# A change to a kernel

A Trainium2 kernel in raw Bass. Each change is traced through the code before it is run; then its result is given, and at the end why.

## The inputs

From the reference program:

~~~python
D_MODEL = 2048
BATCH = 1
SEQ = 256
DEPTH = 2
N_MIXERS = 2
POOL_WINDOWS = (2, 4, 8, 16)
N_POOL_GROUPS = 4
POOL_GROUP_DIM = D_MODEL // N_POOL_GROUPS
ATTN_PATTERNS = ((128, 1), (512, 4), (2048, 16))
N_ATTN_GROUPS = 3
HEAD_DIM = 128
N_SLOTS = 8
GROUP_WIDTH = N_SLOTS * HEAD_DIM
QKV_WIDTH = 3 * N_ATTN_GROUPS * GROUP_WIDTH
BLOCK = 128
N_TOTAL_HEADS = N_ATTN_GROUPS * N_SLOTS
D_FF = 4 * D_MODEL
LN_EPS = 1e-5
DEEPNORM_ALPHA = (2 * DEPTH) ** 0.25
DEEPNORM_BETA = (8 * DEPTH) ** -0.25
N_POOL_LAYERS = (DEPTH + 1) // 2
N_ATTN_LAYERS = DEPTH // 2
DEPTH_2 = 1
MIX_WIDTH = D_MODEL
SSM_WIDTH = MIX_WIDTH // 2
SSM_GROUP = 16
SSM_GROUPS = SSM_WIDTH // SSM_GROUP
SSM_STATE = 64
DT_MIN = 1e-3
DT_MAX = 1e-1
QK_NOPE_DIM = 128
QK_ROPE_DIM = 64
V_HEAD_DIM = 128
MLA_WIDTH = MIX_WIDTH - SSM_WIDTH
MLA_HEADS = MLA_WIDTH // V_HEAD_DIM
Q_LORA_RANK = D_MODEL // 4
KV_LORA_RANK = D_MODEL // 8
ROPE_THETA = 10000.0
Q_BLOCK = 128
CONV_WIDTH = 3
RMS_EPS = 1e-6
def setup_inputs(seed=0):
    out = dict(first_inputs(seed))
    for name, value in second_inputs(seed + 1).items():
        if name != "x":
            out[name + "_2"] = value
    return out
def setup_inputs(seed=0):
    import zlib
    import numpy as np
    out = dict(_drawn_inputs(seed))
    spreads = {}
    factors = {'attn_norm_w_2': 3.322,
     'ssm_lambda_re_2': 200.0,
     'ssm_lambda_im_2': 32.088,
     'ssm_log_dt_2': 35.856,
     'ssm_b_re_2': 44.576,
     'ssm_b_im_2': 45.088,
     'ssm_c_re_2': 44.448,
     'ssm_c_im_2': 44.68,
     'ssm_b_glu_2': 3.357}
    for name, (base, spread) in spreads.items():
        noise = np.random.default_rng([zlib.crc32(name.encode()), seed]).standard_normal(out[name].shape)
        drawn = base * np.exp(spread * noise) if base else spread * noise
        out[name] = __import__('jax').numpy.asarray(drawn.astype(out[name].dtype))
    for name, factor in factors.items():
        out[name] = (out[name] * factor).astype(out[name].dtype)
    return out
~~~

## The kernel

This version passes the check below. Parts that the changes do not touch are left out, as marked.

~~~python
from contextlib import ExitStack
import concourse.bass as bass
from concourse import mybir
F32 = mybir.dt.float32
F32R = mybir.dt.float32r
I32 = mybir.dt.int32
ALU = mybir.AluOpType
ACT = mybir.ActivationFunctionType
AX = mybir.AxisListType
P = 128
T = 256
D = 2048
# ... lines 13 to 16 left out
SLOTS = 4
CW = 2048
# ... lines 19 to 36 left out
STAGES = (("pool_in", 4), ("pool_group", 1), ("pool_out", 4), ("mlp0", 32), ("attn", 24), ("attn_out", 2),
          ("mlp1", 32), ("mixer", 11), ("ffn", 33))
QUAD, N_QUADS = {}, 0
for _name, _n in STAGES:
    QUAD[_name] = N_QUADS
    N_QUADS += _n
BLOCK, _b = {}, 0
for _name, _n in (("pool_in", 4), ("pool_group", 4), ("mlp0", 16), ("mlp1", 16), ("proj", 4), ("ffn", 22)):
    BLOCK[_name] = _b
    _b += _n
UNITS, _u = {}, 4
for _name, _n in (("pool_out", 4), ("mlp0", 64), ("attn_out", 4), ("mlp1", 64), ("ffn", 44)):
    UNITS[_name] = _u
    _u += 2 * _n
TAIL, _t = {}, 0
for _name, _n in (("pool_out", 1), ("mlp0", 4), ("attn_out", 2), ("mlp1", 4), ("out_mla", 2), ("ffn", 4)):
    TAIL[_name] = _t
    _t += _n
# ... lines 55 to 60 stand in the diff
            ("mla_q_norm_w_2", 4), ("mla_kv_norm_w_2", 2), ("ssm_out_norm_w_2", 8), ("mla_out_norm_w_2", 8),
            ("ffn_conv_w_2", 3 * 2 * FF2 // P), ("ffn_conv_b_2", 2 * FF2 // P))
FEAT, N_FEAT = {}, 0
for _name, _n in FEATURES:
    FEAT[_name] = N_FEAT
    N_FEAT += _n
CONSTS = (("ident", P), ("causal", 384), ("slope", 24), ("twin", P),
          ("count", 4 * PAD), ("freq", 1), ("turns", 1), ("quarter", 1), ("right", 1), ("sign", 1), ("ln_eps", 1), ("rms_eps", 1))
# ... lines 69 to 72 left out
LO0, _l = {}, 0
for _name, _n in (("mix0", 8), ("mlp0", 8), ("mix1", 8), ("attn2", 8), ("q", 1), ("kv", 1), ("mla", 8), ("ffn2", 8)):
    LO0[_name] = _l
    _l += _n
TOKEN = {c: i for i, c in enumerate([("mix0", 0), ("mix0", 1), ("mlp0", 0), ("mlp0", 1), ("mix1", 0), ("mix1", 1), ("mlp1", 0), ("attn2", 0),
                                     ("mlp1", 1), ("attn2", 1), ("ffn2", 0), ("ffn2", 1), ("final", 0), ("final", 1)])}
VARIANCE = {c: i for i, c in enumerate(c for c in TOKEN if c[0] != "attn2")}
TURNED = {n: i for i, n in enumerate(("mix0", "mlp0", "mix1", "attn2", "ffn2"))}
GAIN = {"mix0": ("ln_mix_g", 0, "ln_mix_b", 0), "mlp0": ("ln_mlp_g", 0, "ln_mlp_b", 0), "mix1": ("ln_mix_g", DT, "ln_mix_b", DT),
        "attn2": ("attn_norm_w_2", 0, None, 0), "ffn2": ("ffn_norm_w_2", 0, None, 0)}
TURNED_IN = {n: ((0, 1, 2, 3), (4, 5, 6, 7)) for n in TURNED}
TURNED_IN["attn2"] = ((2, 3, 0, 1), (4, 5, 6, 7))
TURNED_IN["ffn2"] = ((0, 1, 4, 5), (2, 3, 6, 7))
ROWS = {n: i for i, n in enumerate(("mix0_g", "mix0_b", "mlp0_g", "mlp0_b", "mix1_g", "mix1_b", "mlp1_g", "mlp1_b", "final_g"))}
# ... lines 87 to 102 left out
PLACE = {c: (QUAD["mixer"] + i // SLOTS, i % SLOTS) for i, c in enumerate(MIXER)}
# ... lines 104 to 112 left out
    def settle(self):
        if self.it is None:
            self.eng.wait_ge(self.sem, self.n)
        else:
            self.eng.wait_ge(self.sem, self.it * self.per + self.n)
# ... lines 118 to 123 left out
def build(nc, x_t, x_rows, gain_rows, weights, ssm_compact, ssm_skip, features, consts, dist_table, ssm_lam, positions, out):
    with ExitStack() as ctx:
# ... lines 126 to 133 left out
        row_mv = sb("row_mv", [P, 2, 2])
        row_std = sb("row_std", [P, 2])
        row_rstd = sb("row_rstd", [P, 2])
# ... lines 137 to 156 left out
        whi = sb("whi", [P, SLOTS, CW], F32R)
        wlo = sb("wlo", [P, SLOTS, CW], F32R)
        resid = sb("resid", [P, 2, D])
# ... lines 160 to 163 left out
        xhi, xlo = x_pair[:, :, 0], x_pair[:, :, 1]
        x_in = at("x_in", 32, [P, DT, T])
        y_x = at("y_x", 48, [P, 4, 4, P])
        staged_at = {"mix0": 68, "mix1": 84, "attn2": 58, "ffn2": 72}
# ... lines 168 to 170 left out
        row_at = {"mix0_g": 40, "mix0_b": 60, "mlp0_g": 78, "mlp0_b": 78, "mix1_g": 40, "mix1_b": 60, "mlp1_g": 68, "mlp1_b": 76,
                  "final_g": 76}
        row = {n: at("row_" + n, k, [P, D]) for n, k in row_at.items()}
# ... lines 174 to 236 left out
        ps = ctx.enter_context(nc.psum_tensor("ps", [P, 8, 512], F32))
# ... lines 238 to 243 left out
        def wait_used(eng, q, s=SLOTS - 1):
            eng.wait_ge(chunk_used, q * SLOTS + (SLOTS + s + 1))
# ... lines 246 to 255 left out
        hi_ready, lo_ready, chunk_used = sem("hi_ready"), sem("lo_ready"), sem("chunk_used")
# ... lines 257 to 262 left out
        tail_done, tok_var, tok_std, tok_xc, tok_turned, tok_y, x_scaled, row_used = (
            sem(n) for n in ("tail_done", "tok_var", "tok_std", "tok_xc", "tok_turned", "tok_y", "x_scaled", "row_used"))
        rows_landed = {n: sem("rows_landed_" + n) for n in ("mix0", "mlp0", "mix1", "mlp1", "final")}
        rows_biased, rows_squared, first_rstd = sem("rows_biased"), sem("rows_squared"), sem("first_rstd")
# ... lines 267 to 270 left out
        rows_made, rows_staged, rows_turned = sem("rows_made"), sem("rows_staged"), sem("rows_turned")
# ... lines 272 to 275 left out
        norm_sq, norm_var, norm_std, norm_y, norm_hi, norm_lo = (
            sem(n) for n in ("norm_sq", "norm_var", "norm_std", "norm_y", "norm_hi", "norm_lo"))
# ... lines 278 to 308 left out
        def row_block(a, tt, nb):
            return a[:, tt, 512 * nb:512 * nb + 512]
# ... lines 311 to 324 left out
        def scan_steps(eng, step, tmp, first, n, j0, j1):
            pairs = slice(first, first + n)
# ... lines 327 to 329 left out
        def scan_levels(eng, step, tmp, first, n):
            pairs = slice(first, first + n)
# ... lines 332 to 335 left out
        def scan_carry(eng, step, tmp, first, n):
            m, pairs = ROUND - 1, slice(first, first + n)
# ... lines 338 to 350 left out
        def scan_shift(eng, step, first, n):
            pairs = slice(first, first + n)
# ... lines 353 to 362 left out
        def copy_y(op, hf, n, rest):
            a, k = n // 4, n % 4
            banks, tiles = (slice(4, 6), slice(0, 4)) if hf == 0 else (slice(6, 7), slice(4, 6)) if rest else (slice(7, 8), slice(6, 8))
# ... lines 366 to 370 left out
        def _(sp):
            def load(q, s, width=CW):
                sp.wait_ge(lo_ready, q * SLOTS + (s + 1))
                sp.dma_start(raw[:, s, 0:width],
                             weights[bass.ds(q * SLOTS + s, 1), :, 0:width].rearrange("a p c -> p (a c)")).then_inc(landed[s], 16)
            xv = x_t.rearrange("(n p) t -> p n t", p=P)
            def load_piece(p, s0, s1, landed_):
                c = slice(512 * p, 512 * p + 512)
# ... lines 379 to 397 left out
            def load_row(name):
                sp.dma_start(row[name][:], gain_rows[ROWS[name]].partition_broadcast(P)).then_inc(rows_landed[name[:-2]], 16)
            for p in range(3):
                sp.wait_ge(piece_lo, 4 * p + 4)
                c = slice(512 * p, 512 * p + 512)
# ... lines 403 to 410 left out
            sp.dma_start(resid[:], x_rows.rearrange("(a p) c -> p a c", p=P)).then_inc(resid_landed, 16)
            load_quads(3, QUAD["mlp0"] + 2)
# ... lines 413 to 416 left out
            load_quads(QUAD["mlp0"] + 2, QUAD["attn"])
# ... lines 418 to 425 left out
            load_quads(QUAD["attn_out"], QUAD["mlp1"] + 2)
# ... lines 427 to 429 left out
            load_row("mlp1_g")
            load_row("mlp1_b")
            load_quads(QUAD["mlp1"] + 2, QUAD["mixer"])
# ... lines 433 to 442 left out
            sp.wait_ge(norm_lo, LO0["attn2"] + 8)
# ... lines 444 to 455 left out
            load_quads(QUAD["ffn"], QUAD["ffn"] + 2)
            sp.wait_ge(norm_lo, LO0["ffn2"] + 8)
            load_row("final_g")
            load_quads(QUAD["ffn"] + 2, N_QUADS)
            ov = out.rearrange("(a p) c -> p a c", p=P)
            for h in range(2):
                c = slice(1024 * h, 1024 * h + 1024)
                sp.wait_ge(tok_y, 2 * h + 2)
                sp.dma_start(ov[:, 0, c], out_rows[:, 0, c]).then_inc(out_landed, 16)
            for nb in (1, 3):
                c = slice(512 * nb, 512 * nb + 512)
# ... lines 467 to 470 left out
        def _(act):
            step = Steps(act, act_steps)
            def hi1(q, s, width=CW):
                act.wait_ge(landed[s], q * 16 + 16)
                act.wait_ge(chunk_used, q * SLOTS + (s + 1))
                act.activation(whi[:, s, 0:width], raw[:, s, 0:width], ACT.Copy).then_inc(hi_ready, 1)
# ... lines 477 to 488 left out
            def norm_root(name):
                k = NORM[name]
                act.wait_ge(norm_lo, LO0[name])
                act.wait_ge(norm_var, k + 1)
                act.activation(std[:], norm_ps(name), ACT.Sqrt, scale=1.0 / (NORMS[k][1] * P), bias=ccol("rms_eps")).then_inc(norm_std, 1)
            def norm_high(name, dst_hi):
# ... lines 495 to 498 left out
                for p in range(PIECES[k]):
                    act.wait_ge(norm_y, t0 + p + 1)
                    act.activation(dst_hi[:, p * w:p * w + w, :], y[:, p * w:p * w + w, :], ACT.Copy).then_inc(norm_hi, 1)
            def row_sqrt(name, tt, eps):
                act.wait_ge(tok_var, VARIANCE[name, tt] + 1)
                act.activation(row_std[:, tt:tt + 1], row_mv[:, tt, 1:2], ACT.Sqrt, bias=ccol(eps)).then_inc(tok_std, 1)
            def x_piece(name, y, tt, p):
                n = 4 * tt + p
                gain, g0, bias, b0 = GAIN[name]
                if LO0[name] + n >= 4:
                    act.wait_ge(norm_lo, LO0[name] + max(0, n - 3))
                act.wait_ge(tok_turned, 8 * TURNED[name] + n + 1)
                for i in range(4):
                    k = 4 * p + i
                    o, turned_x = y[:, p, i, :], ps[:, TURNED_IN[name][tt][p], i * P:i * P + P]
                    if bias is None:
                        ins = act.activation(o, turned_x, ACT.Copy, scale=fcol(gain, g0 + k))
                    else:
                        ins = act.activation(o, turned_x, ACT.Identity, scale=fcol(gain, g0 + k), bias=fcol(bias, b0 + k))
                ins.then_inc(x_scaled, 1)
# ... lines 519 to 525 stand in the diff
                    row_sqrt(name, 0, eps)
                if none:
                    hi1(*PLACE["none", 0], MIXER_WIDTH["none"])
                hi1(q, 0, widths[0])
                if none:
                    x_piece(name, y, 0, 0)
                    hi1(q, 1, widths[1])
                else:
# ... lines 534 to 555 left out
            def table_out(j, last=False):
# ... lines 557 to 561 left out
                for i in range(STEP):
                    rows = slice(32 * i, 32 * i + 32)
# ... lines 564 to 616 left out
            def x_high(p):
                act.wait_ge(x_landed[p], 16)
                act.activation(xhi[:, 4 * p:4 * p + 4, :], x_in[:, 4 * p:4 * p + 4, :], ACT.Copy).then_inc(x_hi_ready, 1)
            x_high(0)
            for s in range(SLOTS):
                act.wait_ge(piece_landed[min(s, 2)], 16)
                act.activation(whi[:, s, 0:512], raw[:, s, 0:512], ACT.Copy).then_inc(piece_hi, 1)
# ... lines 624 to 626 left out
            for p in range(1, 4):
                x_high(p)
                c = slice(512 * p, 512 * p + 512)
                if p < 3:
                    act.wait_ge(piece_landed[p + 2], 16)
                for s in range(SLOTS):
                    if p == 3:
                        act.wait_ge(landed[s], 16)
                    act.activation(whi[:, s, c], raw[:, s, c], ACT.Copy).then_inc(piece_hi if p < 3 else hi_ready, 1)
# ... lines 636 to 642 left out
            def scale_resid(tt):
                act.wait_ge(resid_landed, 16)
                act.mul(resid[:, tt, :], resid[:, tt, :], ALPHA).then_inc(resid_ready, 1)
# ... lines 646 to 660 left out
            def mixed_high(g):
                grp = 3 - g
                act.wait_ge(block_free, 2 + BLOCK["pool_group"] + g + 1)
                act.activation(xhi[:, 4 * grp:4 * grp + 4, :], u_pad[:, g, :, PAD:PAD + T], ACT.Copy).then_inc(y_hi, 1)
# ... lines 665 to 702 left out
            tail("mix0", "ln_eps", y_x, QUAD["mlp0"])
            mlp("mlp0", True)
            tail("mlp0", "ln_eps", y_x, QUAD["attn"], ATTN_WIDTHS[0])
# ... lines 706 to 738 left out
                for s in range(SLOTS):
                    hi1(q + 3, s, ATTN_WIDTHS[0][s] if h < N_HEADS - 1 else CW)
            for h in range(N_HEADS):
                attn_head(h)
            exps(N_HEADS - 1)
            copy_turned(N_HEADS - 1)
            copy_head(N_HEADS - 1)
            hi4(QUAD["attn_out"] + 1)
# ... lines 747 to 753 stand in the diff
                act.activation(row_std[:, tt:tt + 1], row_square[:, tt:tt + 1], ACT.Sqrt, scale=1.0 / D, bias=ccol("rms_eps")).then_inc(tok_std, 1)
            row_sqrt("mlp1", 0, "ln_eps")
            hi1(QUAD["mixer"], 0)
            hi1(QUAD["mixer"], 1)
            row_squares(0)
            square_root(0)
            act.wait_ge(first_rstd, 1)
            for nb in range(4):
                act.activation(row_block(xn, 0, nb), row_block(resid, 0, nb), ACT.Copy, scale=row_rstd[:, 0:1]).then_inc(tok_xc, 1)
            x_piece("attn2", y_x, 0, 0)
            row_sqrt("mlp1", 1, "ln_eps")
            x_piece("attn2", y_x, 0, 1)
            hi1(QUAD["mixer"], 2)
            x_piece("attn2", y_x, 0, 2)
            row_squares(1)
            square_root(1)
            hi1(QUAD["mixer"], 3)
            x_piece("attn2", y_x, 0, 3)
            for p in range(4):
                x_piece("attn2", y_x, 1, p)
# ... lines 774 to 778 left out
            def copy_u(b):
                if b == 0:
                    act.wait_ge(rows_turned, 2 * ROWED["attn2"] + 2)
# ... lines 782 to 803 left out
            stage("attn2", 0)
            hi_mixer(4, 7)
            stage("attn2", 1)
# ... lines 807 to 874 left out
            def mla_high(h):
# ... lines 876 to 878 left out
                act.activation(mla_hi[:, h, :], mla_out[:, h, :], ACT.Copy, scale=fcol("mla_out_norm_w_2", h)).then_inc(norm_hi, 1)
# ... lines 880 to 924 left out
            tail("ffn2", "rms_eps", y_x, QUAD["ffn"], none=True)
            q0, b0, h0, n = QUAD["ffn"], BLOCK["ffn"], HIDDEN["ffn"], FF2 // HID
            def conv_first(g, half_):
                act.wait_ge(tile_summed, g * 8 + (WIDE["ffn"] + 4 * half_ + 4))
# ... lines 929 to 955 left out
            hi4_first("ffn2", q0 + 1)
# ... lines 957 to 965 left out
            for nb in (0, 2):
                o = row_block(out_rows, 1, nb)
                act.activation(o, o, ACT.Copy, scale=row_rstd[:, 1:2]).then_inc(final_scaled, 1)
# ... lines 969 to 973 left out
        def _(dve):
            step = Steps(dve, dve_steps)
            def lo1(q, s, width=CW):
                dve.wait_ge(hi_ready, q * SLOTS + (s + 1))
                dve.tensor_tensor(wlo[:, s, 0:width], raw[:, s, 0:width], whi[:, s, 0:width].bitcast(F32),
                                  ALU.subtract).then_inc(lo_ready, 1)
# ... lines 980 to 986 left out
            def norm(name, gain, src, dst_hi, dst_lo):
# ... lines 988 to 994 left out
                def lo(p):
                    dve.wait_ge(norm_hi, LO0[name] + p + 1)
                    a = slice(p * w, p * w + w)
                    dve.tensor_tensor(dst_lo[:, a, :], y[:, a, :], dst_hi[:, a, :].bitcast(F32), ALU.subtract).then_inc(norm_lo, 1)
# ... lines 999 to 1025 left out
            def close_stats(tt, rms):
# ... lines 1027 to 1034 left out
                ins.then_inc(tok_var, 1)
            def open_rstd(name, tt):
                dve.wait_ge(tok_std, TOKEN[name, tt] + 1)
                step(dve.reciprocal(row_rstd[:, tt:tt + 1], row_std[:, tt:tt + 1]))
                step.settle()
# ... lines 1040 to 1048 left out
            def x_low(name, y, tt, p):
                dve.wait_ge(norm_hi, LO0[name] + 4 * tt + p + 1)
                o = slice(4 * p, 4 * p + 4), slice(tt * P, tt * P + P)
                dve.tensor_tensor(xlo[:, o[0], o[1]], y[:, p], xhi[:, o[0], o[1]].bitcast(F32), ALU.subtract).then_inc(norm_lo, 1)
            def tail(name, last, sem_, base, y, q, widths=(CW,) * 4, none=False, scale=None):
                rms, n = GAIN[name][2] is None, len(last)
                def add_last(i):
                    nb, banks, place, _ = last[i]
                    wait_used(dve, *place)
# ... lines 1058 to 1114 left out
            def lo4_first(name, out_, q):
                for s in range(SLOTS):
                    lo1(q + 1, s)
                dve.wait_ge(rows_turned, 2 * ROWED[name] + 2)
# ... lines 1119 to 1144 left out
            dve.sem_inc(lo_ready, SLOTS)
# ... lines 1146 to 1169 left out
            def x_low_first(p):
                a = slice(4 * p, 4 * p + 4)
                dve.wait_ge(x_hi_ready, p + 1)
                dve.tensor_tensor(xlo[:, a, :], x_in[:, a, :], xhi[:, a, :].bitcast(F32), ALU.subtract).then_inc(x_lo_ready, 1)
            x_low_first(0)
            for s in range(SLOTS):
                dve.wait_ge(piece_hi, s + 1)
                dve.tensor_tensor(wlo[:, s, 0:512], raw[:, s, 0:512], whi[:, s, 0:512].bitcast(F32), ALU.subtract).then_inc(piece_lo, 1)
            lr, li, dt = lam[:, 0, :], lam[:, 1, :], par[:, 0, :]
            for p in range(1, 4):
                x_low_first(p)
                c = slice(512 * p, 512 * p + 512)
                for s in range(SLOTS):
                    if p < 3:
                        dve.wait_ge(piece_hi, 4 * p + s + 1)
                    else:
                        dve.wait_ge(hi_ready, s + 1)
                    dve.tensor_tensor(wlo[:, s, c], raw[:, s, c], whi[:, s, c].bitcast(F32),
                                      ALU.subtract).then_inc(piece_lo if p < 3 else lo_ready, 1)
                if p == 1:
# ... lines 1190 to 1192 left out
                    dve.sem_inc(angles_ready, 1)
# ... lines 1194 to 1196 left out
            dve.sem_inc(angles_ready, 1)
            reduce_angle(par[:, 3, :], par[:, 4, :], par[:, 5, :], 1.0 / TWO_PI, 0.25, TWO_PI / 4)
            dve.sem_inc(angles_ready, 1)
            lo1(2, 0)
# ... lines 1201 to 1253 left out
            def mixed_low(g):
                grp = 3 - g
                dve.wait_ge(y_hi, g + 1)
                dve.tensor_tensor(xlo[:, 4 * grp:4 * grp + 4, :], u_pad[:, g, :, PAD:PAD + T],
                                  xhi[:, 4 * grp:4 * grp + 4, :].bitcast(F32), ALU.subtract).then_inc(y_lo, 1)
                lo1(QUAD["pool_out"], g)
            g0 = QUAD["pool_group"]
            rope_angles()
            lo1(2, 1)
            pooled_mean(0)
            lo1(2, 2)
            pooled_low(0)
            reduce_angle(rope_wave[:], rope_angle, rope_tmp, ccol("turns"), ccol("quarter"), ccol("right"))
            dve.sem_inc(angles_ready, 1)
            lo1(2, 3)
            lo1(3, 0)
# ... lines 1270 to 1273 left out
            lo1(3, 1)
# ... lines 1275 to 1277 left out
            lo1(3, 2)
            pooled_low(1)
            factor_power(2)
            lo1(3, 3)
            factor_power(1)
            factor_power(0)
            lo1(g0, 0)
            step(dve.tensor_scalar(z_pow[:, 2], z_pow[:, 1], -1.0, None, ALU.mult))
            step.settle()
            dve.sem_inc(table_ready, 1)
            lo1(g0, 1)
            pooled_mean(2)
            lo1(g0, 2)
            pooled_low(2)
            lo1(g0, 3)
# ... lines 1293 to 1309 left out
            tail("mix0", [(3, (6, 7), (q + 3, 3), TAIL["pool_out"] + 1)], down_free, u + 6, y_x, QUAD["mlp0"])
            mlp("mlp0")
            tail("mlp0", mlp_tail("mlp0"), down_free, UNITS["mlp0"] + 120, y_x, QUAD["attn"], ATTN_WIDTHS[0])
# ... lines 1313 to 1338 left out
            def attn_head(h):
                q = h * 3 + QUAD["attn"]
                lo1(q + 1, 0)
                if h:
                    shift(h - 1)
                lo1(q + 1, 1)
                if h:
                    probs(h - 1)
                lo1(q + 1, 2)
                lo1(q + 1, 3)
                for n in range(4):
                    sum_qk(h, n)
                    lo1(q + 2, n, ATTN_WIDTHS[2][n])
                if h:
                    head_low(h - 1)
                for n in range(4, 6):
                    sum_qk(h, n)
                    lo1(q + 3, n - 4, ATTN_WIDTHS[0][n - 4] if h < N_HEADS - 1 else CW)
                for s in range(2, SLOTS):
                    lo1(q + 3, s, ATTN_WIDTHS[0][s] if h < N_HEADS - 1 else CW)
            attn_head(0)
            dve.wait_ge(dist_landed, 16)
            dve.wait_ge(rows_landed["mlp0"], 16)
            rescale_gain("mlp0", "mlp0_g", row_used)
            for h in range(1, N_HEADS - 1):
                attn_head(h)
            dve.wait_ge(rows_landed["mlp0"], 32)
# ... lines 1366 to 1369 left out
            head_low(N_HEADS - 1)
            q, u = QUAD["attn_out"], UNITS["attn_out"]
            lo1(q + 1, 0)
            lo1(q + 1, 1)
            for nb in range(2):
                wait_used(dve, q, nb + 2)
                add_block(nb, 2 * nb, down_free, 2, u + 2 * nb + 2)
                lo1(q + 1, nb + 2)
# ... lines 1378 to 1391 stand in the diff
            dve.wait_ge(rows_landed["mlp1"], 32)
            for i, (nb, banks, _, done) in enumerate(last):
# ... lines 1394 to 1401 stand in the diff
                if i == 1:
# ... lines 1403 to 1421 stand in the diff
            def steps_of(hf, j0, j1):
                scan_steps(dve, step, scan_tmp, 16 * hf, SCAN_DVE, j0, j1)
            def close_scan(hf):
                for s0 in range(0, SCAN_DVE, 6):
                    scan_carry(dve, step, scan_tmp, 16 * hf + s0, 6)
                scan_shift(dve, step, 16 * hf, SCAN_DVE)
                dve.sem_inc(scan_done, 1)
            def wave_k():
# ... lines 1430 to 1468 left out
            def gate_y(i):
                a = slice(2 * i, 2 * i + 2)
                dve.wait_ge(glu_sig, i + 1)
                dve.sem_inc(fill_free, 1)
# ... lines 1473 to 1483 left out
            def add_ssm(nb):
                wait_used(dve, *PLACE["out_ssm", 2 * nb + 1])
                for tt in range(2):
                    r = row_block(resid, tt, nb)
# ... lines 1488 to 1490 left out
            def mla_low(h):
                dve.wait_ge(norm_hi, LO0["mla"] + h + 1)
                dve.scalar_tensor_tensor(out=mla_lo[:, h, :], in0=mla_out[:, h, :], scalar=fcol("mla_out_norm_w_2", h),
                                         in1=mla_hi[:, h, :].bitcast(F32), op0=ALU.mult, op1=ALU.subtract).then_inc(norm_lo, 1)
# ... lines 1495 to 1562 left out
            for nb in range(2):
# ... lines 1564 to 1566 left out
                for tt in range(2):
                    r = row_block(resid, tt, nb)
# ... lines 1569 to 1576 left out
            tail("ffn2", last, fill_free, FILL["out_mla", 2], y_x, QUAD["ffn"], none=True, scale=mla_rstd)
            q0, h0, n = QUAD["ffn"], HIDDEN["ffn"], FF2 // HID
# ... lines 1579 to 1593 left out
            def group(g, q, q_up, adds, last=False):
# ... lines 1595 to 1597 left out
                lo1(q, 0)
# ... lines 1599 to 1602 left out
                for s in range(1, SLOTS):
                    sum_tile(value_sum, q_up, s, s)
                    lo1(q, s)
# ... lines 1606 to 1614 left out
                for s in range(SLOTS):
# ... lines 1616 to 1619 left out
                    lo1(q + 1, s)
# ... lines 1621 to 1632 left out
            def finish_first():
                open_rstd("final", 0)
                for nb in range(4):
                    dve.scalar_tensor_tensor(out=row_block(out_rows, 0, nb), in0=row_block(resid, 0, nb), scalar=row_rstd[:, 0:1],
                                             in1=row["final_g"][:, 512 * nb:512 * nb + 512], op0=ALU.mult, op1=ALU.mult).then_inc(tok_y, 1)
# ... lines 1638 to 1640 left out
            q, base = q0 + 3 * n - 1, UNITS["ffn"] + 8 * (n - 1)
            for nb in range(4):
                dve.wait_ge(tail_done, TAIL["ffn"] + nb + 1)
# ... lines 1644 to 1657 left out
            dve.reciprocal(row_rstd[:, 1:2], row_std[:, 1:2]).then_inc(final_rstd, 1)
            dve.wait_ge(final_rstd, 1)
            for nb in (1, 3):
                o = row_block(out_rows, 1, nb)
                dve.tensor_scalar(o, o, row_rstd[:, 1:2], None, ALU.mult).then_inc(tok_y, 1)
        @block.gpsimd
        def _(pool):
# ... lines 1665 to 1690 left out
            pool.sem_inc(inner_stored, 16)
            pool.sem_inc(tables_stored, 48)
            pool.sem_inc(job_copied, 1)
            pool.sem_inc(lags_copied, 1)
            pool.wait_ge(table_ready, 1)
            step.settle()
            with pool.Fori(0, JOBS) as j:
# ... lines 1698 to 1700 left out
                for e in range(2):
                    tile = bass.ds(j * 2 + e, 1)
                    def product(first, table, n, both, wide):
# ... lines 1704 to 1711 left out
                        for g in range(2):
                            rows = slice(64 * g, 64 * g + 64)
# ... lines 1714 to 1721 left out
                pool.sem_inc(job_ready, 1)
# ... lines 1723 to 1747 left out
            pool.sem_inc(powers_ready, 1)
            rest = 16 - SCAN_DVE
            for hf in range(2):
# ... lines 1751 to 1757 left out
                pool.sem_inc(scan_rest_done, 1)
            for i in range(4):
                a = slice(2 * i, 2 * i + 2)
# ... lines 1761 to 1779 left out
        def _(pe):
            pe.sem_inc(chunk_used, SLOTS)
            pe.sem_inc(block_free, 2)
            pe.sem_inc(down_free, 4)
            pe.sem_inc(head_lo, 1)
            def chunk(q, s):
                pe.wait_ge(lo_ready, q * SLOTS + (SLOTS + s + 1))
# ... lines 1787 to 1790 left out
            def tile(o, s, off, stride, kts, xh, xl, x_ready=None):
                for k in range(kts):
                    if x_ready is not None and k % 4 == 0:
                        pe.wait_ge(x_ready[0], x_ready[1] + k // 4 + 1)
                    c = slice(off + k * stride, off + k * stride + P)
                    ins = three(o, whi[:, s, c], wlo[:, s, c], xh[:, k, :], xl[:, k, :], k == 0, k == kts - 1)
                return ins
            def wide_high(q, s, o, ks):
                for k in ks:
                    c = slice(k * P, k * P + P)
                    ins = pe.matmul(o, whi[:, s, c], x_pair[:, k].rearrange("p h t -> p (h t)"), start=k == 0, stop=False)
                return ins
            def wide_low(q, s, o, ks):
                for k in ks:
                    c = slice(k * P, k * P + P)
                    ins = pe.matmul(o[:, 0:T], wlo[:, s, c], xhi[:, k, :], start=False, stop=k == DT - 1)
                return ins
            def wide_tile(q, s, bank, n_used):
                pe.wait_ge(hi_ready, q * SLOTS + (s + 1))
                wide_high(q, s, ps[:, bank, :], range(DT))
                chunk(q, s)
                wide_low(q, s, ps[:, bank, :], range(DT)).then_inc(chunk_used, n_used)
# ... lines 1813 to 1819 left out
            def rows_first(name, q, width, between):
                for tt in range(2):
                    o, t = ps[:, ROWED_IN[name] + tt, 0:width], slice(tt * P, tt * P + P)
                    for p in range(4):
                        n = LO0[name] + 4 * tt + p + 1
                        pe.wait_ge(norm_hi, n)
                        pe.wait_ge(hi_ready, q * SLOTS + (p + 1))
                        for j in range(4):
                            pe.matmul(o, xhi[:, 4 * p + j, t], whi[:, p, j * width:j * width + width], start=p + j == 0, stop=False)
                        if tt:
                            for j in range(4):
                                pe.matmul(o, xhi[:, 4 * p + j, t], wlo[:, p, j * width:j * width + width], start=False, stop=False)
                        pe.wait_ge(norm_lo, n)
                        for j in range(4):
                            ins = pe.matmul(o, xlo[:, 4 * p + j, t], whi[:, p, j * width:j * width + width], start=False,
                                            stop=tt == 1 and p + j == 6)
                        if tt:
                            ins.then_inc(chunk_used, 1)
                        elif p == 2:
                            between()
                    if tt == 0:
                        for p in range(4):
                            chunk(q, p)
                            for j in range(4):
# ... lines 1844 to 1852 stand in the diff
                    for i in range(4):
                        ins = pe.transpose(block_ps(set_)[:, i, tt * P:tt * P + P], staged[name][:, tt, i * P:i * P + P], ccol("ident"))
                    ins.then_inc(rows_turned, 1)
            def wide_second(name, q, w):
                pe.wait_ge(rows_staged, 2 * ROWED[name] + 1)
                wide_tile(q, 0, 0, 1)
                turn_rows(name, 1)
                wide_tile(q, 1, 1, 1)
# ... lines 1861 to 1863 left out
            def quad_tile(q, set_, s, slot, n_used, x_ready=None, order=range(DT), free=False):
                chunk(q, slot)
                o = block_ps(set_)[:, s, :]
                for n, k in enumerate(order):
                    if x_ready is not None and n % 4 == 0:
                        pe.wait_ge(x_ready[0], x_ready[1] + n // 4 + 1)
                    c = slice(k * P, k * P + P)
                    ins = three(o, whi[:, s, c], wlo[:, s, c], xhi[:, k, :], xlo[:, k, :], n == 0, n == DT - 1)
                    if free and n in (3, 7):
                        ins.then_inc(x_tail_free, 1)
                ins.then_inc(chunk_used, n_used)
# ... lines 1875 to 1888 left out
            def rows_tile(o, s, tt, kts, xh, xl, first, last, j0=0):
                t = slice(tt * P, tt * P + P)
                for j, k in enumerate(kts, j0):
                    c = slice(j * 512, j * 512 + 512)
                    pe.matmul(o, xh[:, k, t], whi[:, s, c], start=first and j == 0, stop=False)
                    pe.matmul(o, xh[:, k, t], wlo[:, s, c], start=False, stop=False)
                    ins = pe.matmul(o, xl[:, k, t], whi[:, s, c], start=False, stop=last and j == 3)
                return ins
            def turn_x(name, src, tt):
                for nb in range(4):
                    pe.wait_ge(tok_xc, 8 * TURNED[name] + 4 * tt + nb + 1)
                    for i in range(4):
                        c = slice(512 * nb + i * P, 512 * nb + i * P + P)
                        ins = pe.transpose(ps[:, TURNED_IN[name][tt][nb], i * P:i * P + P], src[:, tt, c], ccol("ident"))
                    ins.then_inc(tok_turned, 1)
            def down(q, u, hidden, between=None):
                pe.wait_ge(hidden_lo, hidden)
                for s in range(SLOTS):
                    if s == 2 and between is not None:
                        between()
                    chunk(q, s)
# ... lines 1910 to 1912 left out
                    ins.then_inc(chunk_used, 1)
            def down_last(q, u, hidden, hi, lo, tables=False, between=None):
                pe.wait_ge(hidden_lo, hidden)
                for tt in range(2):
                    if tt and tables:
                        ssm_tables(JOBS - 1)
                    for s in range(SLOTS):
                        if tt == 0:
                            chunk(q, s)
# ... lines 1922 to 1925 left out
                        rows_tile(ps[:, 4 + s, :], s, tt, range(4), hi, lo, True, True).then_inc(chunk_used if tt else tail_done, 1)
                        if tt and s == 1 and between is not None:
                            between()
# ... lines 1929 to 1941 left out
            def mlp(name, other, tables=False):
# ... lines 1943 to 1949 left out
                def turn_other():
                    pe.wait_ge(down_free, other)
                    turn_x(first, resid, 1)
                def turn_next():
                    pe.wait_ge(job_copied, JOBS + 1)
                    pe.wait_ge(lags_copied, JOBS + 1)
                    turn_x("mlp0", resid, 0)
                pe.wait_ge(block_free, b0 + 2)
                rows_first(first, q0, 512, turn_other)
# ... lines 1959 to 1969 left out
            for p in range(4):
                for s in range(SLOTS):
# ... lines 1972 to 1976 left out
                    else:
                        pe.wait_ge(hi_ready, s + 1)
                    for k in ks:
                        pe.matmul(o, whi[:, s, k * P:k * P + P], xhi[:, k, :], start=k == 0, stop=False)
                    if s == 0:
                        pe.wait_ge(x_lo_ready, p + 1)
                    for k in ks:
                        pe.matmul(o, whi[:, s, k * P:k * P + P], xlo[:, k, :], start=False, stop=False)
                    if p < 3:
                        pe.wait_ge(piece_lo, 4 * p + s + 1)
                    else:
                        chunk(0, s)
                    for k in ks:
                        ins = pe.matmul(o, wlo[:, s, k * P:k * P + P], xhi[:, k, :], start=False, stop=k == DT - 1)
                    if p == 3:
                        ins.then_inc(chunk_used, 1)
            for b in range(1, 4):
                quad_block(b, b % 2, b + 1)
            for g in range(4):
# ... lines 1996 to 1998 left out
                chunk(QUAD["pool_group"], g)
                for nt in range(4):
                    ins = tile(block_ps(b % 2)[:, nt, :], g, nt * P, 512, 4, pool_hi[g % 3], pool_lo[g % 3])
                ins.then_inc(chunk_used, 1)
            q, u = QUAD["pool_out"], UNITS["pool_out"]
            def pool_rows(n, tt, s):
                return rows_tile(down_ps(n)[:, tt, :], s, tt, range(12 - 4 * s, 16 - 4 * s), xhi, xlo, s == 0, s == 3)
            for nb in range(3):
                pe.wait_ge(down_free, u + 2 * nb - 2)
                for s in range(SLOTS):
                    chunk(q + nb, s)
# ... lines 2010 to 2012 left out
                    pool_rows(nb, 1, s).then_inc(chunk_used, 1)
            pe.wait_ge(down_free, u + 4)
            for s in range(SLOTS):
                chunk(q + 3, s)
                ins = pool_rows(3, 0, s)
            ins.then_inc(tail_done, 1)
            pe.wait_ge(block_free, 2 + BLOCK["mlp0"])
            pe.wait_ge(table_landed, 32)
            for s in range(SLOTS):
                pool_rows(3, 1, s).then_inc(chunk_used, 1)
                if s == 1:
                    turn_x("mix0", resid, 0)
            mlp("mlp0", u + 8, True)
            def turn_attn():
                pe.wait_ge(down_free, UNITS["mlp0"] + 128)
                turn_x("mlp0", resid, 1)
            def v_part(h, j):
# ... lines 2030 to 2032 left out
                chunk(q, j)
                for tt in range(2):
                    o, t = ps[:, tt, 0:V_ROW], slice(tt * P, tt * P + P)
                    for k in range(4 * j, 4 * j + 4):
                        c = slice((k - 4 * j) * V_ROW, (k - 4 * j + 1) * V_ROW)
                        pe.matmul(o, xhi[:, k, t], whi[:, j, c], start=k == 0, stop=False)
                        pe.matmul(o, xhi[:, k, t], wlo[:, j, c], start=False, stop=False)
                        ins = pe.matmul(o, xlo[:, k, t], whi[:, j, c], start=False, stop=k == DT - 1)
                ins.then_inc(chunk_used, 1)
# ... lines 2042 to 2070 left out
            def attn_head(h):
# ... lines 2072 to 2076 left out
                else:
                    rows_first("mlp0", QUAD["attn"], V_ROW, turn_attn)
# ... lines 2079 to 2092 left out
            low, high = range(4), range(4, 8)
            chunk(q, 0)
            pe.wait_ge(qk_summed, 6 * N_HEADS - 2)
            head_rows(0, 0, 0, low)
            scores(N_HEADS - 1)
            head_rows(0, 1, 0, low).then_inc(chunk_used, 1)
            chunk(q, 1)
            head_rows(1, 0, 1, low)
            head_rows(1, 1, 1, low).then_inc(chunk_used, 1)
            chunk(q, 2)
            head_rows(0, 0, 2, high[0:2])
            turn(N_HEADS - 1)
            head_rows(0, 1, 2, high[0:2])
            pe.wait_ge(head_lo, N_HEADS)
            for tt in range(2):
                head_rows(0, tt, 2, high[2:3], 2)
            mix(N_HEADS - 1, 1)
            pe.wait_ge(head_lo, 1 + N_HEADS)
            head_rows(0, 0, 2, high[3:4], 3)
            head_rows(0, 1, 2, high[3:4], 3).then_inc(chunk_used, 1)
            chunk(q, 3)
            head_rows(1, 0, 3, high)
            head_rows(1, 1, 3, high).then_inc(chunk_used, 1)
            for tt in range(2):
                for s in range(SLOTS):
                    if tt == 0:
                        chunk(q + 1, s)
                    ins = head_rows(2 + s // 2, tt, s, high if s % 2 else low)
                    if tt:
                        ins.then_inc(chunk_used, 1)
                        if s == 1:
                            turn_x("mix1", resid, 0)
                    elif s % 2:
                        ins.then_inc(tail_done, 1)
            mlp("mlp1", u + 8)
            turn_x("attn2", xn, 0)
            def turn_mixer():
                pe.wait_ge(down_free, UNITS["mlp1"] + 128)
                turn_x("attn2", xn, 1)
# ... lines 2132 to 2156 left out
            def twin_k():
                pe.wait_ge(k_wave_ready, 1)
                pe.matmul(half(3, 0), ccol("twin"), k_waved[:], start=True, stop=True).then_inc(rope_done, 1)
            def proj_tile(i):
                if i % 4 == 0:
                    pe.wait_ge(block_free, n0 + i // 4 + 1)
                q, s = PLACE["proj", i]
                if i == 14:
# ... lines 2165 to 2171 stand in the diff
            for i in range(5, 7):
                proj_tile(i)
            drive(0)
            drive(1)
            for i in range(7, 10):
                proj_tile(i)
            drive(2)
            drive(3)
# ... lines 2180 to 2188 left out
            def project_q(h):
                q, s = PLACE["mla", h]
                chunk(q, s)
# ... lines 2192 to 2197 left out
            def project_kv(h):
                s = PLACE["mla", h][1]
                tile(half(1, 0), s, 1024, 256, 2, ckv_hi, ckv_lo)
                for tt in range(2):
                    o = ps[:, 1, T + tt * HD:T + (tt + 1) * HD]
                    for k in range(2):
                        c, t = slice(1024 + k * 256 + P, 1024 + k * 256 + 256), slice(tt * P, tt * P + P)
                        pe.matmul(o, ckv_hi[:, k, t], whi[:, s, c], start=k == 0, stop=False)
                        pe.matmul(o, ckv_hi[:, k, t], wlo[:, s, c], start=False, stop=False)
                        ins = pe.matmul(o, ckv_lo[:, k, t], whi[:, s, c], start=False, stop=k == 1)
                ins.then_inc(chunk_used, 1)
            def mla_scores(h):
# ... lines 2210 to 2213 left out
                for qt in range(2):
                    o = ps[:, 2, 128 * qt:128 + 256 * qt]
                    t, keys = slice(qt * P, qt * P + P), slice(0, P + P * qt)
# ... lines 2217 to 2230 left out
            def fill_glu(i, j):
                n = FILL["glu", i]
                q, s = PLACE["glu", i]
                if j == 0:
# ... lines 2235 to 2239 left out
                    chunk(q, s)
                ins = tile(half(6 + n % 2, j), s, j * P, 256, 8, gelu_hi, gelu_lo, (gelu_lo_ready, 0) if i + j == 0 else None)
                if j:
                    ins.then_inc(chunk_used, 1)
# ... lines 2244 to 2247 left out
            def out_ready(kind, i):
                n = FILL[kind, i // 2]
                chunk(*PLACE[kind, i])
# ... lines 2251 to 2258 left out
                elif i < 2:
                    pe.wait_ge(norm_lo, LO0["mla"] + 4 * i + 4)
            def out_fill(kind, i, tt):
# ... lines 2262 to 2264 left out
                if tt:
                    ins.then_inc(chunk_used, 1)
# ... lines 2267 to 2282 left out
            pe.wait_ge(norm_lo, LO0["q"] + 1)
            project_q(0)
            pe.wait_ge(norm_lo, LO0["kv"] + 1)
# ... lines 2286 to 2320 left out
            for tt in range(2):
                for i in range(4, 8):
# ... lines 2323 to 2325 left out
                    if tt:
                        ins.then_inc(chunk_used, 2 if i == 7 else 1)
                        if i == 5:
                            turn_x("ffn2", xn, 0)
                    elif i % 2:
                        ins.then_inc(tail_done, 1)
            def turn_ffn():
                pe.wait_ge(fill_free, FILL["out_mla", 2] + 4)
                turn_x("ffn2", xn, 1)
            q0, b0, h0, n = QUAD["ffn"], BLOCK["ffn"], HIDDEN["ffn"], FF2 // HID
            w0 = WIDE["ffn"]
# ... lines 2337 to 2340 left out
            rows_first("ffn2", q0, 512, turn_ffn)
            wide_second("ffn2", q0 + 1, w0)
            with pe.Fori(0, n - 1) as g:
                up(g + 1, g * 3 + (q0 + 2))
                down(g * 3 + (q0 + 4), g * 8 + UNITS["ffn"], g + (h0 + 1))
            down_last(q0 + 3 * n - 1, UNITS["ffn"] + 8 * (n - 1), h0 + n, end_hi, end_lo)
# ... lines 2347 to 2376 left out
def pack_weights(i):
# ... lines 2378 to 2389 left out
    def ffn(up, down):
# ... lines 2391 to 2463 left out
~~~

## The check

Each version is built for the chip and then run in the instruction-level simulator with its race detector on. The run must end, and the outputs must be finite and agree with the reference within bounds. A version can fail by a data race, a semaphore race, a deadlock, NaN or inf, wrong values, a read of memory that it has not written, or a refusal by the build. The simulator fills memory that was never written with NaN and refuses most reads of bytes that still belong to an earlier tile.

## Change 1, to the kernel above

~~~diff
--- before.py
+++ after.py
@@ -55,6 +55,7 @@
 HIDDEN = {"mlp0": 0, "mlp1": FF // HID, "ffn": 2 * FF // HID}
 WIDE = {"mlp0": 0, "mlp1": FF // P, "ffn": 2 * FF // P}
 ROWED = {"mix0": 0, "mix1": 1, "attn2": 2, "ffn2": 3}
+ROWED_QUAD = {"mix0": "mlp0", "mix1": "mlp1", "attn2": "mixer", "ffn2": "ffn"}
 ROWED_IN = {"mix0": 0, "mlp0": 0, "mix1": 0, "attn2": 2, "ffn2": 0}
 FEATURES = (("pool_scale", DT), ("ln_mix_g", 2 * DT), ("ln_mix_b", 2 * DT), ("ln_mlp_g", 2 * DT), ("ln_mlp_b", 2 * DT),
             ("attn_norm_w_2", DT), ("ffn_norm_w_2", DT), ("ssm_d_2", 8), ("ssm_b_glu_2", 8),
@@ -519,7 +520,10 @@
                 act.wait_ge(x_scaled, 8 * TURNED[name] + n + 1)
                 act.activation(xhi[:, 4 * p:4 * p + 4, tt * P:tt * P + P], y[:, p], ACT.Copy).then_inc(norm_hi, 1)
             def stage(name, tt):
-                act.wait_ge(rows_made, 2 * ROWED[name] + tt + 1)
+                if tt == 0:
+                    act.wait_ge(rows_made, ROWED[name] + 1)
+                else:
+                    wait_used(act, QUAD[ROWED_QUAD[name]])
                 act.activation(staged[name][:, tt, :], ps[:, ROWED_IN[name] + tt, :], ACT.Copy).then_inc(rows_staged, 1)
             def tail(name, eps, y, q, widths=(CW,) * 4, none=False):
                 if name != "mlp0":
@@ -747,7 +751,7 @@
             tail("mix1", "ln_eps", y_x, QUAD["mlp1"])
             mlp("mlp1")
             def row_squares(tt):
-                act.wait_ge(rows_biased, tt + 1)
+                act.wait_ge(rows_biased, 4 * tt + 4)
                 act.activation(xn[:, tt, :], resid[:, tt, :], ACT.Square, accum_out=row_square[:, tt:tt + 1]).then_inc(rows_squared, 1)
             def square_root(tt):
                 act.wait_ge(rows_squared, tt + 1)
@@ -1378,14 +1382,13 @@
             tail("mix1", [(2, (4, 5), (q + 1, 1), TAIL["attn_out"] + 1), (3, (6, 7), (q + 1, 3), TAIL["attn_out"] + 2)], down_free, u + 4,
                  y_x, QUAD["mlp1"])
             mlp("mlp1")
-            def gain_rows_of(tt):
-                dve.wait_ge(tok_var, VARIANCE["mlp1", tt] + 1)
-                step(dve.scalar_tensor_tensor(out=resid[:, tt, :], in0=resid[:, tt, :], scalar=row_mv[:, tt, 0:1], in1=row["mlp1_g"][:],
+            def gain_block(tt, nb):
+                r = row_block(resid, tt, nb)
+                step(dve.scalar_tensor_tensor(out=r, in0=r, scalar=row_mv[:, tt, 0:1], in1=row["mlp1_g"][:, 512 * nb:512 * nb + 512],
                                               op0=ALU.subtract, op1=ALU.mult))
-                step.settle()
-            def bias_rows_of(tt):
-                open_rstd("mlp1", tt)
-                dve.scalar_tensor_tensor(out=resid[:, tt, :], in0=resid[:, tt, :], scalar=row_rstd[:, tt:tt + 1], in1=row["mlp1_b"][:],
+            def bias_block(tt, nb):
+                r = row_block(resid, tt, nb)
+                dve.scalar_tensor_tensor(out=r, in0=r, scalar=row_rstd[:, tt:tt + 1], in1=row["mlp1_b"][:, 512 * nb:512 * nb + 512],
                                          op0=ALU.mult, op1=ALU.add).then_inc(rows_biased, 1)
             q, base = QUAD["mixer"], UNITS["mlp1"] + 120
             last = mlp_tail("mlp1")
@@ -1394,8 +1397,12 @@
                 dve.wait_ge(tail_done, done)
                 add_half(0, nb, banks[0], down_free, base + i + 1)
             close_stats(0, False)
-            gain_rows_of(0)
-            bias_rows_of(0)
+            dve.wait_ge(tok_var, VARIANCE["mlp1", 0] + 1)
+            for nb in range(4):
+                gain_block(0, nb)
+            open_rstd("mlp1", 0)
+            for nb in range(4):
+                bias_block(0, nb)
             for i, (nb, banks, place, _) in enumerate(last):
                 wait_used(dve, *place)
                 add_half(1, nb, banks[1], down_free, base + 4 + i + 1)
@@ -1403,19 +1410,30 @@
                     dve.wait_ge(tok_std, TOKEN["attn2", 0] + 1)
                     dve.reciprocal(row_rstd[:, 0:1], row_std[:, 0:1]).then_inc(first_rstd, 1)
             close_stats(1, False)
-            gain_rows_of(1)
+            dve.wait_ge(tok_var, VARIANCE["mlp1", 1] + 1)
+            gain_block(1, 0)
+            gain_block(1, 1)
             x_low("attn2", y_x, 0, 0)
-            bias_rows_of(1)
+            gain_block(1, 2)
+            gain_block(1, 3)
+            open_rstd("mlp1", 1)
+            bias_block(1, 0)
+            bias_block(1, 1)
             x_low("attn2", y_x, 0, 1)
+            bias_block(1, 2)
+            bias_block(1, 3)
             lo1(q, 0)
             x_low("attn2", y_x, 0, 2)
-            dve.wait_ge(rows_biased, 2)
+            dve.wait_ge(rows_biased, 8)
             normalise("attn2", 1)
             x_low("attn2", y_x, 0, 3)
-            for s in range(1, SLOTS):
-                lo1(q, s)
-            for p in range(4):
-                x_low("attn2", y_x, 1, p)
+            lo1(q, 1)
+            x_low("attn2", y_x, 1, 0)
+            lo1(q, 2)
+            x_low("attn2", y_x, 1, 1)
+            lo1(q, 3)
+            x_low("attn2", y_x, 1, 2)
+            x_low("attn2", y_x, 1, 3)
             def lo_mixer(i0, i1):
                 for c in MIXER[i0:i1]:
                     lo1(*PLACE[c], MIXER_WIDTH[c[0]] if c[0] in MIXER_WIDTH else CW)
@@ -1844,9 +1862,36 @@
                                 ins = pe.matmul(o, xhi[:, 4 * p + j, t], wlo[:, p, j * width:j * width + width], start=False, stop=p + j == 6)
                         if name in ROWED:
                             ins.then_inc(rows_made, 1)
-                if name in ROWED:
-                    pe.wait_ge(chunk_used, q * SLOTS + 2 * SLOTS)
-                    pe.sem_inc(rows_made, 1)
+            def rows_mixed(name, q, width, between):
+                def place(tt):
+                    return ps[:, ROWED_IN[name] + tt, 0:width], slice(tt * P, tt * P + P)
+                def high(tt, p):
+                    o, t = place(tt)
+                    n = LO0[name] + 4 * tt + p + 1
+                    pe.wait_ge(norm_hi, n)
+                    pe.wait_ge(hi_ready, q * SLOTS + (p + 1))
+                    for j in range(4):
+                        pe.matmul(o, xhi[:, 4 * p + j, t], whi[:, p, j * width:j * width + width], start=p + j == 0, stop=False)
+                    pe.wait_ge(norm_lo, n)
+                    for j in range(4):
+                        pe.matmul(o, xlo[:, 4 * p + j, t], whi[:, p, j * width:j * width + width], start=False, stop=False)
+                def low(tt, p):
+                    o, t = place(tt)
+                    chunk(q, p)
+                    for j in range(4):
+                        ins = pe.matmul(o, xhi[:, 4 * p + j, t], wlo[:, p, j * width:j * width + width], start=False, stop=p + j == 6)
+                    return ins
+                for p in range(4):
+                    high(0, p)
+                    if p == 2:
+                        between()
+                for p in range(4):
+                    ins = low(0, p)
+                    if p == 3:
+                        ins.then_inc(rows_made, 1)
+                    high(1, p)
+                for p in range(4):
+                    low(1, p).then_inc(chunk_used, 1)
             def turn_rows(name, set_):
                 for tt in range(2):
                     pe.wait_ge(rows_staged, 2 * ROWED[name] + tt + 1)
@@ -2165,7 +2210,7 @@
                     quad_tile(q, i // 4 % 2, i % 4, s, 1, order=LAST_ORDER, free=True)
                 else:
                     quad_tile(q, i // 4 % 2, i % 4, s, 1)
-            rows_first("attn2", QUAD["mixer"], 512, turn_mixer)
+            rows_mixed("attn2", QUAD["mixer"], 512, turn_mixer)
             pe.wait_ge(rows_staged, 2 * ROWED["attn2"] + 1)
             proj_tile(4)
             turn_rows("attn2", 0)
~~~

### Trace

1. Hunks in order.
 - New dict `ROWED_QUAD`: names to stages.
 - `stage`: tt=0 waits `rows_made` at `ROWED[name] + 1`; tt=1 waits `chunk_used` through `wait_used`. Reads a bank, writes `staged`.
 - `row_squares`: threshold on `rows_biased` goes from tt+1 to 4tt+4.
 - `gain_rows_of`/`bias_rows_of` become 512-column blocks on `resid`, `row_mv`, `row_rstd`, `mlp1_g`, `mlp1_b`.
 - The tt=0 sequence becomes four gains, `open_rstd`, four biases.
 - The tt=1 sequence interleaves blocks with `x_low` and `lo1`; the DVE waits `rows_biased` 8.
 - `rows_first` loses its closing wait and `rows_made` increment; new `rows_mixed` (banks 2 and 3, `whi`, `wlo`, `xhi`, `xlo`).
 - `attn2` calls `rows_mixed`.

2. Count of `rows_made`. The tt=0 branch still does `if name in ROWED: ins.then_inc(rows_made, 1)`. The attention call passes `"mlp0"`, which is not in `ROWED`, so it adds nothing. Order: mix0 gives 1, mix1 gives 2, attn2 gives 3 (`if p == 3: ins.then_inc(rows_made, 1)`), ffn2 gives 4. The waits are 1, 2, 3, 4. They match one to one, and the increment now always rides on a matmul.

3. Does the tt=1 wait cover all writes of the second bank? `wait_used` with s=3 gives q*4 + (4+3+1) = 4q+8. The removed wait was `q * SLOTS + 2 * SLOTS` = 4q+8, the same number. The stage map is mlp0, mlp1, mixer, ffn, which agrees with the q given to each call. The initial `pe.sem_inc(chunk_used, SLOTS)` makes 4q+4 the value before quad q is used and 4q+8 after its fourth chunk. In `rows_first`, the fourth tt=1 increment sits on the last matmul (p=3, j=3). The Trainium skill's TensorE page states that matmuls start and complete in program order, so every bank write has landed. Only PE increments `chunk_used` in the printed code, and nothing printed clears it; later increments keep a `wait_ge` true. Closed.

4. Does the PE lose an ordering it needed with the removed wait? Next comes `pe.wait_ge(rows_staged, 2 * ROWED[name] + 1)`, and `wide_tile(q, 0, 0, 1)` writes bank 0, which stage 0 has read. `turn_rows(name, 1)` waits for `rows_staged` +2 before `wide_tile(q, 1, 1, 1)` writes bank 1. Stage 1 no longer needs any PE sequencer step, so no cycle is added. For attn2, `proj_tile(4)` follows the wait for stage 0 and `turn_rows` follows for stage 1, as printed. Closed.

5. `rows_mixed` arithmetic. Bank 2 (tt=0): `high(0,0)` has start at p+j=0; each p adds xhi·whi and xlo·whi; `low(0,p)` adds xhi·wlo, stop at p+j=6, only p=3, j=3. Bank 3 (tt=1): same terms, start at `high(1,0)`, stop at `low(1,3)`. Every product appears once for p=0..3. Could the two open groups clear each other's bits? The Trainium skill's PSUM page confines the clear to one bank; these are banks 2 and 3. No fault.

6. Banks 2 and 3 earlier hold the tt=0 transposes (`TURNED_IN["attn2"][0] = (2, 3, 0, 1)`). `high(0,0)` waits `norm_hi` LO0+1, reached after `x_piece(0,0)` has read bank 2. `high(1,0)` waits LO0+5, past `x_piece(0,1)`, which read bank 3. The tt=1 transposes go to banks 4 to 7 inside `between()`, after the `down_free` wait of `turn_mixer`. Stage 0 reads bank 2 while PE continues in bank 3: different banks, and bank 2's last write carries `rows_made`. No collision.

7. Release of weights. `chunk_used` now rises only on `low(1,p)`, the last read of slot p: `high(0,p)`, `low(0,p)` and `high(1,p)` all precede it. The ACT's `hi_mixer(4, 7)` overwrites quad mixer slots by waiting on (q+1)*4+s+1 = 4q+5+s, exactly the increment of `low(1,s)`. Before it, `stage("attn2", 0)` needs only `low(0,3)`. Safe.

8. Deadlock search over the mixed order. PE `high(0,0..2)` needs norm_lo LO0+3 and hi_ready of slots 0..2. ACT supplies slots 0 and 1, then slot 2 before `x_piece(0,2)`; DVE supplies `x_low(0,0..2)` before `normalise`. Then `between()` needs the normalised tt=1 rows: DVE waits `rows_biased` 8, its own earlier increments, and ACT's `square_root(1)`, itself behind `rows_biased` 8 and `x_piece(0,2)`. None needs `between()`. Next `high(0,3)` needs `x_low(0,3)`, directly after `normalise`. Then:
 - `low(0,0)`: `lo1(q,0)` done. `high(1,0)`: `x_low(1,0)` after `lo1(q,1)`.
 - `low(0,1)`: done. `high(1,1)`: `x_low(1,1)` after `lo1(q,2)`.
 - `low(0,2)`: done. `high(1,2)`: `x_low(1,2)` after `lo1(q,3)`.
 - `low(0,3)`: done. `high(1,3)`: `x_low(1,3)` is last.
 ACT's `x_piece(1,p)` waits norm_lo LO0+p+1, so p=3 needs LO0+4, given by `x_low(0,3)`. The DVE waits of `x_low` and `lo1` are on earlier ACT pieces. No cycle.

9. Gain to bias on the DVE. The Trainium skill warns that the DRAIN after every DVE op does not make a same-engine read-after-write safe. Each `gain_block` is counted by `step(...)`. For tt=0 four gains are followed by `open_rstd`, whose `step.settle()` waits for the total count, reciprocal included. `bias_block` reads `resid` and `row_rstd` only after that. For tt=1 the four gains also all precede `open_rstd("mlp1", 1)`, and bias 0 to 3 follow. The gains need `row_mv`, and `tok_var` is awaited before each group. The body of `Steps.__call__` is left out, but its use is the old one. Column slices 512nb..512nb+512 match between `row_block` and the gain and bias rows, and cover 2048.

10. `rows_biased` totals. tt=0 raises 1..4, tt=1 raises 5..8. ACT waits 4 and 8; DVE waits 8 before `normalise("attn2", 1)`. Could ACT's wait for 4 be met by a tt=1 block? The DVE is strict FIFO, so the fourth increment belongs to bias (0,3). No other printed wait on this semaphore remains.

11. Reuse of `row_rstd[:, 0:1]`: the DVE's second reciprocal follows `tok_std` TOKEN attn2,0 = 7, waiting for 8, which ACT raises after `row_squares(0)`, hence after all four tt=0 biases. `row_std[:, 0:1]` is rewritten by ACT after the same point. Token order mlp1,0 (6), attn2,0 (7), mlp1,1 (8), attn2,1 (9) agrees with ACT's order.

12. New interleavings: `x_low(0,0)` between gains needs only `x_piece(0,0)`, which precedes ACT's `row_sqrt("mlp1", 1)`. `x_low(0,1)` between biases needs `x_piece(0,1)`, which follows that root and waits for no later bias. `y_x` occupies 48 to 56 KiB and the gain and bias rows 68 to 84, so they do not overlap. SP waits `norm_lo` LO0+8, after all biases on the DVE.

13. Weighing: no fault was found. The riskiest new access is ACT's read of bank 3 without the old PE handshake; `wait_used(act, QUAD[ROWED_QUAD[name]])`, equal to 4q+8 and met by `low(1, 3)`, closes it. The second is the in-place block chain on `resid`, closed by `settle` in `open_rstd`. Residual doubt lies in left-out users such as `hi4_first`. The forecast is a pass.

Verdict before the run: it passes the check (chance of passing: 88 in 100).

### Result

The version passed the check. It also gave the right result on a Trainium2 chip.

## Why change 1 passed

A near version deadlocked:

~~~text
DeadlockException: Deadlock detected!
simulate(): machine quiescent with 56 timeline(s) still parked — deadlock:
  core 0 I-12070: parked on SemWait { wait: SyncWait { sync_type: semaphore, id: 151, ant_name: Some("rows_staged"), wait_mode: sem_ge_imm, wait_value: Some(6), wait_reg: None }, receive_overhead_ns: 29 }
  core 0 I-12
~~~

From that version to this one:

~~~diff
--- before.py
+++ after.py
@@ -56,4 +56,5 @@
 WIDE = {"mlp0": 0, "mlp1": FF // P, "ffn": 2 * FF // P}
 ROWED = {"mix0": 0, "mix1": 1, "attn2": 2, "ffn2": 3}
+ROWED_QUAD = {"mix0": "mlp0", "mix1": "mlp1", "attn2": "mixer", "ffn2": "ffn"}
 ROWED_IN = {"mix0": 0, "mlp0": 0, "mix1": 0, "attn2": 2, "ffn2": 0}
 FEATURES = (("pool_scale", DT), ("ln_mix_g", 2 * DT), ("ln_mix_b", 2 * DT), ("ln_mlp_g", 2 * DT), ("ln_mlp_b", 2 * DT),
@@ -520,5 +521,8 @@
                 act.activation(xhi[:, 4 * p:4 * p + 4, tt * P:tt * P + P], y[:, p], ACT.Copy).then_inc(norm_hi, 1)
             def stage(name, tt):
-                act.wait_ge(rows_made, 2 * ROWED[name] + tt + 1)
+                if tt == 0:
+                    act.wait_ge(rows_made, ROWED[name] + 1)
+                else:
+                    wait_used(act, QUAD[ROWED_QUAD[name]])
                 act.activation(staged[name][:, tt, :], ps[:, ROWED_IN[name] + tt, :], ACT.Copy).then_inc(rows_staged, 1)
             def tail(name, eps, y, q, widths=(CW,) * 4, none=False):
@@ -1859,7 +1863,4 @@
                         if name in ROWED:
                             ins.then_inc(rows_made, 1)
-                if name in ROWED:
-                    pe.wait_ge(chunk_used, q * SLOTS + 2 * SLOTS)
-                    pe.sem_inc(rows_made, 1)
             def rows_mixed(name, q, width, between):
                 def place(tt):
~~~

The easiest place to break is the count behind `stage(name, tt)`. `rows_first` now raises `rows_made` once for mix0, mix1 and ffn2, and `rows_mixed` once for attn2. The tt=0 waits `ROWED[name] + 1` are therefore 1, 2, 3, 4 for totals of 1, 2, 3, 4.

The tt=1 read uses `wait_used(act, QUAD[ROWED_QUAD[name]])`, which is `chunk_used` at 4q+8. For attn2 that value comes from `low(1, p).then_inc(chunk_used, 1)` at p=3, on the last matmul into bank 3. The Trainium skill's TensorE page says matmuls complete in program order.

In the near version `rows_first`, with its old tail, gave two increments per call for a name in `ROWED`, so mix0 and mix1 left 4. `rows_mixed` added only one, making 5. `act.wait_ge(rows_made, 2 * ROWED[name] + tt + 1)` wants 5 and then 6 for attn2. The 6 never comes, so ACT never runs the second staging copy. `rows_staged` stays at 5, and `turn_rows("attn2", 0)` waits for 2*2+1+1 = 6, the value in the message. The message names no engine for that wait; PE is likely. The deciding rule comes from the code: each threshold must be no higher than a sum that the increments reach.

The trace in hindsight. The forecast was right. Steps 2 and 3 decided it: one `rows_made` increment per rowed call against waits 1 to 4, and 4q+8 for the second bank. Recounted, steps 7 (4q+5+s), 10 (4 and 8) and 11 (8) also hold. Step 7 leaned on the left-out body of `hi_mixer`, step 9 on `Steps.__call__`, and step 12 on the left-out `at`, taken as counting KiB. The pass settles for the simulator the doubt about left-out users such as `hi4_first`; the separate chip run gave the right result. The trace never tested what the old threshold would do beside the single increment of `rows_mixed`, which is the near version's fault.

To carry over. When a shared routine gets a variant that raises a semaphore a different number of times, add up the running total over all calls in order and compare it with every wait, including formulas such as `2 * ROWED[name] + tt + 1`. If one threshold moves to another semaphore, check that its value falls on the last write of what is then read.
